# A change to a kernel

A Trainium2 kernel in raw Bass. Each change is traced through the code before it is run; then its result is given, and at the end why.

## The inputs

From the reference program:

~~~python
D_MODEL = 1024
BATCH = 1
SEQ = 512
DEPTH = 1
DEC_BATCH = 8
DEC_SEQ = 16
PAST_LEN = 512
CHUNK = 64
Q_BLOCK = 128
GDN_HEADS = 4
GDN_DK = 128
GDN_DV = 128
CONV_W = 4
DIFF_HEADS = 4
DIFF_DK = 64
DIFF_DV = 128
ROT_DIM = DIFF_DK // 4
ROPE_THETA = 500000.0
D_FF = 2816
EPS = 1e-6
GDN_QK = GDN_HEADS * GDN_DK
GDN_V = GDN_HEADS * GDN_DV
CONV_CH = 2 * GDN_QK + GDN_V
DIFF_QK = DIFF_HEADS * 2 * DIFF_DK
DIFF_V = DIFF_HEADS * DIFF_DV
MIX_WIDTH = GDN_V + DIFF_V
IN_SPLITS = [CONV_CH,
             CONV_CH + GDN_HEADS,
             CONV_CH + 2 * GDN_HEADS,
             CONV_CH + 2 * GDN_HEADS + GDN_V,
             CONV_CH + 2 * GDN_HEADS + GDN_V + DIFF_QK,
             CONV_CH + 2 * GDN_HEADS + GDN_V + 2 * DIFF_QK]
IN_COLS = IN_SPLITS[-1] + DIFF_V
kernel_name = 'hymba_gdn_diffattn_macaron_stream_step'
_drawn_inputs = setup_inputs
def setup_inputs(seed: int = 0) -> dict:
    key = jax.random.key(seed)
    ks = jax.random.split(key, 32)
    nrm = lambda i, shape, s: jax.random.normal(ks[i], shape, jnp.float32) * s
    dt = jnp.exp(jax.random.uniform(ks[9], (DEPTH, GDN_HEADS), jnp.float32, math.log(1e-3), math.log(1e-1)))
    return {
        'x_prompt': nrm(0, (BATCH, SEQ, D_MODEL), 1.0),
        'x_sample': nrm(1, (DEC_BATCH, DEC_SEQ, D_MODEL), 1.0),
        'cache_k': nrm(2, (DEPTH, DEC_BATCH, PAST_LEN, DIFF_HEADS, 2, DIFF_DK), 1.0),
        'cache_v': nrm(3, (DEPTH, DEC_BATCH, PAST_LEN, DIFF_HEADS, DIFF_DV), 1.0),
        'state_gdn': nrm(4, (DEPTH, DEC_BATCH, GDN_HEADS, GDN_DK, GDN_DV), 1.0),
        'state_conv': nrm(5, (DEPTH, DEC_BATCH, CONV_W - 1, CONV_CH), 1.0),
        'ffn1_norm': 1.0 + nrm(6, (DEPTH, D_MODEL), 0.02),
        'ffn1_w_gu': nrm(7, (DEPTH, D_MODEL, 2 * D_FF), D_MODEL ** -0.5),
        'ffn1_w_down': nrm(8, (DEPTH, D_FF, D_MODEL), D_FF ** -0.5),
        'mix_norm': 1.0 + nrm(10, (DEPTH, D_MODEL), 0.02),
        'w_in': nrm(11, (DEPTH, D_MODEL, IN_COLS), D_MODEL ** -0.5),
        'conv_w': nrm(12, (DEPTH, CONV_W, CONV_CH), CONV_W ** -0.5),
        'a_log': jnp.log(jax.random.uniform(ks[13], (DEPTH, GDN_HEADS), jnp.float32, 1.0, 16.0)),
        'dt_bias': dt + jnp.log(-jnp.expm1(-dt)),
        'gdn_out_norm': 1.0 + nrm(14, (DEPTH, GDN_DV), 0.02),
        'q_norm': 1.0 + nrm(15, (DEPTH, DIFF_DK), 0.02),
        'k_norm': 1.0 + nrm(16, (DEPTH, DIFF_DK), 0.02),
        'lambda_q': nrm(17, (DEPTH, 2, DIFF_DK), 0.1),
        'lambda_k': nrm(18, (DEPTH, 2, DIFF_DK), 0.1),
        'diff_out_norm': 1.0 + nrm(19, (DEPTH, DIFF_DV), 0.02),
        'w_out': nrm(20, (DEPTH, MIX_WIDTH, D_MODEL), MIX_WIDTH ** -0.5),
        'ffn2_norm': 1.0 + nrm(21, (DEPTH, D_MODEL), 0.02),
        'ffn2_w_gu': nrm(22, (DEPTH, D_MODEL, 2 * D_FF), D_MODEL ** -0.5),
        'ffn2_w_down': nrm(23, (DEPTH, D_FF, D_MODEL), D_FF ** -0.5),
    }
def setup_inputs(seed=0):
    import zlib
    import numpy as np
    out = dict(_drawn_inputs(seed))
    spreads = {}
    factors = {'ffn1_norm': 4.52,
     'gdn_out_norm': 8.0,
     'q_norm': 6.048,
     'lambda_q': 2.824,
     'lambda_k': 3.833,
     'diff_out_norm': 6.214,
     'ffn2_norm': 8.0}
    for name, (base, spread) in spreads.items():
        noise = np.random.default_rng([zlib.crc32(name.encode()), seed]).standard_normal(out[name].shape)
        drawn = base * np.exp(spread * noise) if base else spread * noise
        out[name] = __import__('jax').numpy.asarray(drawn.astype(out[name].dtype))
    for name, factor in factors.items():
        out[name] = (out[name] * factor).astype(out[name].dtype)
    return out
~~~

## The kernel

This version passes the check below. Parts that the changes do not touch are left out, as marked.

~~~python
import math
from contextlib import ExitStack
import numpy as np
import concourse.bass as bass
from concourse import mybir
F32 = mybir.dt.float32
F32R = mybir.dt.float32r
ALU = mybir.AluOpType
ACT = mybir.ActivationFunctionType
AX = mybir.AxisListType
P = 128
D = 1024
KT = D // P
PROMPT = 512
STREAMS, STEP = 8, 16
TOK = PROMPT + STREAMS * STEP
TT = TOK // P
# ... lines 18 to 20 left out
EPS = 1e-6
BANK = 512
ARENA = 16640
ARENA_END = 229368
IN_COLS = 3592
HEADS = 4
DK = 64
MAPS = 2
CONV_T = 12
# ... lines 30 to 43 left out
CONST, CONST_COLS = const_layout()
# ... lines 45 to 72 left out
        self.nc, self.at, self.end = nc, start, end
# ... lines 74 to 80 left out
def raw(t):
    return t.bitcast(F32)
def build(nc, io):
    ctx = ExitStack()
    sem = lambda name: ctx.enter_context(nc.semaphore(name))
    with ctx:
        keep = Region(nc, ARENA, ARENA_END)
        x_tok = keep.put("x_tok", [P, TT, D])
        h_at = keep.at
        hT_hi = keep.put("hT_hi", [P, KT, TOK], F32R)
        hT_lo = keep.put("hT_lo", [P, KT, TOK], F32R)
        h_end = keep.at
        gain_at = keep.at
        gain = keep.put("gain", [P, D])
        x_norm = keep.put("x_norm", [P, 2, D])
        sq_junk = keep.put("sq_junk", [P, D])
        scratch_end = keep.at
        stats = keep.put("stats", [P, 4, TT])
        consts = keep.put("consts", [P, CONST_COLS])
# ... lines 100 to 102 left out
        ident = const("ident")
# ... lines 104 to 127 left out
        wd[1][0] = nc.alloc_sbuf_tensor_at("wd10", [P, 2, BANK], F32, offset=over_ring.at) \
            if over_ring.at + 4096 <= ring_end else x_norm[:, 0, :].rearrange("p (a b) -> p a b", a=2)
# ... lines 130 to 136 stand in the diff
            def __init__(self, of, base):
                self.sem, self.base = of, base
            def __call__(self, n):
                return self.sem, self.base + n
        norm_sems = {n: sem(f"norm_{w}") for n, w in dict(
            sq="mean_square",
            var="inverse",
            rstd="root",
            xn="scaled",
# ... lines 146 to 152 stand in the diff
                self.sq, self.var, self.rstd, self.xn = (
                    Count(norm_sems[n], NORM_STEPS[n] * rounds) for n in ("sq", "var", "rstd", "xn"))
                self.tr, self.hi, self.lo = (
                    Count(norm_sems[n], NORM_STEPS[n] * r) for n in ("tr", "hi", "lo"))
        ffn_sems = {n: sem(f"ffn_{w}") for n, w in dict(
            hi="gate_up_hi", lo="gate_up_lo",
# ... lines 159 to 169 left out
        class Ffn:
            def __init__(self, r, norm):
# ... lines 172 to 174 left out
                (self.hi, self.lo, self.mm, self.silu, self.a, self.dhi, self.dlo, self.dmm,
                 self.out, self.res) = (Count(ffn_sems[n], FFN_STEPS[n] * r) for n in
# ... lines 177 to 241 stand in the diff
            return psum[b], psum[b + 1]
        def ffn_sync(sp, s, w_gu, w_down, before=None):
            gu = w_gu.rearrange("(k p) c -> p k c", p=P)
            def load(j, slot):
                for which in range(2):
                    sp.dma_start(raw_gu[:, slot, which],
                                 gu[:, :, bass.ds(which * FF + j * P, P)]).then_inc(s.w[slot].sem, 16)
# ... lines 249 to 257 left out
            with sp.Fori(1, FT // 2) as pair:
                j = 2 * pair
                for slot in range(2):
                    sp.wait_ge(*s.lo(2 * (j + slot) - 2))
# ... lines 262 to 272 left out
        def gu_split_act(act, s, j, slot):
            act.wait_ge(*s.w[slot](16 * (j - slot) + 32))
            for which in range(2):
                nc.scalar.activation(gu_hi[:, slot, which], raw_gu[:, slot, which],
                                     ACT.Copy).then_inc(s.hi.sem, 1)
        def gu_split_dve(dve, s, j, slot):
            for which in range(2):
                dve.wait_ge(*s.hi(2 * j + which + 1))
                nc.vector.tensor_tensor(gu_lo[:, slot, which], raw_gu[:, slot, which],
                                        raw(gu_hi[:, slot, which]), ALU.subtract)\
                    .then_inc(s.lo.sem, 1)
        def ffn_act(act, s):
# ... lines 285 to 307 left out
            act.wait_ge(*s.lo(2 * FT))
# ... lines 309 to 313 left out
            for half in range(2):
                for c, (a, b) in enumerate(CH):
# ... lines 316 to 329 left out
                    with act.Fori(a // 2, b // 2) as pair:
                        j = 2 * pair
# ... lines 332 to 338 stand in the diff
                for part in range(2):
                    dve.wait_ge(*s.silu(2 * j + part + 1))
                    nc.vector.tensor_tensor(aT[:, j, part * HALF:(part + 1) * HALF],
                                            silu_gate[:, slot, part * HALF:(part + 1) * HALF],
                                            u[part][:, 0:HALF], ALU.mult).then_inc(s.a.sem, 1)
            gu_split_dve(dve, s, 1, 1)
            hidden(0, 0)
            with dve.Fori(1, FT // 2) as pair:
                j = 2 * pair
                gu_split_dve(dve, s, j, 0)
                hidden(j - 1, 1)
                gu_split_dve(dve, s, j + 1, 1)
                hidden(j, 0)
            def down_split(half, c, j, slot):
                a, _ = CH[c]
                n = 2 * (half * FT + j)
                dve.wait_ge(*s.dhi(n + 1))
                nc.vector.tensor_tensor(a_lo[:, slot, :], aT[:, j, :], raw(a_hi[:, slot, :]),
                                        ALU.subtract).then_inc(s.dlo.sem, 1)
                dve.wait_ge(*s.dhi(n + 2))
                nc.vector.tensor_tensor(wd_lo[:, slot, :], wd[half][c][:, j - a, :],
                                        raw(wd_hi[:, slot, :]), ALU.subtract).then_inc(s.dlo.sem, 1)
            down_split(0, 0, 0, 0)
            hidden(FT - 1, 1)
            down_split(0, 0, 1, 1)
            for half in range(2):
                for c, (a, b) in enumerate(CH):
                    if half == 0 and c == 0:
                        continue
                    with dve.Fori(a // 2, b // 2) as pair:
                        j = 2 * pair
                        for slot in range(2):
                            down_split(half, c, j + slot, slot)
# ... lines 372 to 378 stand in the diff
            cols = x_tok[:, t, half * BANK:(half + 1) * BANK]
            nc.vector.scalar_tensor_tensor(cols, psum[(half * TT + t) % 8], 0.5, cols,
                                           ALU.mult, ALU.add).then_inc(s.res.sem, 1)
# ... lines 382 to 386 left out
        def ffn_pe(pe, s):
# ... lines 388 to 396 left out
            pe.wait_ge(*s.n.lo(2 * TT))
            for slot in range(2):
                pe.wait_ge(*s.lo(2 * slot + 2))
                gate_up(slot, slot)
            with pe.Fori(1, FT // 2) as pair:
                j = 2 * pair
                for slot in range(2):
                    pe.wait_ge(*s.lo(2 * (j + slot) + 2))
# ... lines 405 to 448 left out
        q_tok = mixm.put("q_tok", [P, TT, BANK])
# ... lines 450 to 478 left out
        Rm, nwT, u_sb, S_p = (g2.put(n, H4) for n in "Rm nwT u_sb S_p".split())
        tx_at = g2.at
        Tm, Xm = g2.put("Tm", H4), g2.put("Xm", H4)
# ... lines 482 to 487 left out
        qd_exp = [wide("qd_exp0", ge_at), wide("qd_exp1", tx_at)]
        S_s = [g2.put("S_s0", [P, STREAMS, P]), wide("S_s1", ARENA)]
        w_exp = [g2.put("w_exp0", [P, STREAMS, P]), wide("w_exp1", ARENA + 4096)]
# ... lines 491 to 501 left out
        V_c = [V_c, nc.alloc_sbuf_tensor_at("V_c1", [P, 4, BANK], F32, offset=v_at)]
        V_n = [a2.put("V_n0", [STEP, BANK]), a1.put("V_n1", [STEP, BANK])]
        p_at = a2.at
        pr = a2.put("pr", [P, 2, BANK])
        ps = nc.alloc_sbuf_tensor_at("ps", [P, PAST + STEP], F32, offset=p_at)
# ... lines 507 to 513 stand in the diff
        o_hi = wout.put("o_hi", [P, 2, BANK], F32R)
        o_lo = wout.put("o_lo", [P, 2, BANK], F32R)
        mn, on = Norm(1), Norm(2)
        N = {n: sem(n) for n in """
# ... lines 518 to 523 left out
            scaled pooled tr_scaled act_T kbT_ready diff decay_exp decay kk masked ct r0 t0 t0c x_mm
            x_copied level_mm level_upd w_mm nw u_mm u_copied o_mm o_copied S_ready S_stored
            exp_ready zero_exp u4_mm ue_ready o4_mm oc4 ss_ready gls
# ... lines 527 to 533 stand in the diff
        s_K = [sem(f"k_cache_loaded{i}") for i in range(2)]
        s_V = [sem(f"v_cache_loaded{i}") for i in range(2)]
        s_ss_in = [sem(f"stream_state_loaded{i}") for i in range(2)]
        s_ss_out = [sem(f"stream_state_stored{i}") for i in range(2)]
        x_mid = nc.dram_tensor("x_mid", [TOK, D], F32, kind="Internal").ap()
        w_in = io["w_in"][0].rearrange("(k p) c -> p k c", p=P)
        w_out = io["w_out"][0].rearrange("(k p) c -> p k c", p=P)
        V = nc.vector
# ... lines 542 to 548 left out
        def conv_sync(sp):
            rows = conv_rows[:]
            sp.wait_ge(*f1.res(2 * TT))
            sp.dma_start(rows[0:24, :], io["state_conv"][0].rearrange("b w c -> (b w) c"))\
                .then_inc(N["conv_rows_loaded"], 16)
            sp.dma_start(rows[24:28, :], io["conv_w"][0]).then_inc(N["conv_rows_loaded"], 16)
# ... lines 555 to 558 left out
            sp.wait_ge(*mn.lo(2 * TT))
            for dst, src in ((gdn_gain[:], io["gdn_out_norm"].to_broadcast([P, P])),
# ... lines 561 to 568 left out
                sp.dma_start(dst, src).then_inc(N["params_loaded"], 16)
            sp.dma_start(x_mid[0:PROMPT, :].rearrange("(t p) c -> p t c", p=P), x_tok[:, 0:4, :])\
                .then_inc(N["x_spilled"], 16)
            sp.dma_start(x_mid[PROMPT:TOK, :], x_tok[:, 4, :]).then_inc(N["x_spilled"], 16)
# ... lines 573 to 576 left out
                    load(j + slot, slot)
            sp.wait_ge(N["conv_lo"], CONV_T - 1)
# ... lines 579 to 586 stand in the diff
                sp.dma_start(raw_b[:, hg % 2],
                             w_in[:, 4 * kh:4 * kh + 4, Z_COL + BANK * g:Z_COL + BANK * (g + 1)])\
                    .then_inc(s_gw[hg % 2], 16)
            sp.wait_ge(N["qk_done"], 4)
            sp.wait_ge(N["group_evac"], 3 * TT)
            for name, dims, src in (("k", "(h m d)", k_tok), ("v", "(h d)", v_tok)):
                row = dims[1:-1]
                sp.dma_start(io[f"{name}_prompt"][0, 0].rearrange(f"(t p) {row} -> p t {dims}", p=P),
                             src[:, 0:4, :]).then_inc(N["kv_stored"], 16)
                sp.dma_start(io[f"{name}_sample"][0].rearrange(f"b s {row} -> (b s) {dims}"),
                             src[:, 4, :]).then_inc(N["kv_stored"], 16)
        def conv_act(act):
# ... lines 599 to 602 left out
            def pad(j, slot):
                act.wait_ge(N["conv_product"], j + 1)
                a, b = psum[2 * slot], psum[2 * slot + 1]
                x = xp[:, slot, :]
                for dst, src in ((x[:, 3:3 + HALF], a[:, 0:HALF]),
# ... lines 608 to 610 left out
                    nc.scalar.activation(dst, src, ACT.Copy).then_inc(N["conv_padded"], 1)
# ... lines 612 to 618 left out
            with act.Fori(1, CONV_T // 2) as pair:
                j = 2 * pair
                act.wait_ge(N["conv_product"], j - 1)
# ... lines 622 to 693 left out
        def conv_pe(pe):
# ... lines 695 to 699 left out
            def product(j, slot):
# ... lines 701 to 706 left out
                last.then_inc(N["conv_product"], 1)
            pe.wait_ge(*mn.lo(2 * TT))
# ... lines 709 to 717 left out
            pe.wait_ge(N["conv_lo"], CONV_T + 1)
            pe.wait_ge(N["conv_padded"], 3 * (CONV_T - 1))
            product(CONV_T, 0)
            pe.wait_ge(N["conv_sum"], 11 * CONV_T)
            for i in range(3):
                for c in range(4):
                    last = nc.tensor.transpose(psum[5 + i][0:27, c * P:(c + 1) * P],
                                               tail[:, 4 * i + c, :], ident)
                last.then_inc(N["tail_transposed"], 1)
        GROUPS = (1, 2, 3, 0)
        def group_act(act):
            def split(n):
# ... lines 730 to 735 stand in the diff
                m = i * TT + t
                if m < 2:
                    act.wait_ge(N["conv_sum"], 11 * CONV_T)
                else:
                    act.wait_ge(N["row_sums"], m - 1)
                act.wait_ge(N["group_evac"], m + 1)
                nc.scalar.activation(sq_rows[m % 2][:], (q_tok, k_tok)[i][:, t, :], ACT.Square)\
                    .then_inc(N["row_squares"], 1)
# ... lines 744 to 765 left out
        def evac(act, i, t):
            act.wait_ge(N["group_step"], (i + 1) * KT)
# ... lines 768 to 960 left out
        def gate_act(act):
# ... lines 962 to 972 left out
            for dst, src in ((G_EC, G_CUM), (G_ER, G_E), (G_ET, G_TOT)):
                nc.scalar.activation(gt(dst), gt(src), ACT.Exp).then_inc(N["gate_act"], 1)
# ... lines 975 to 992 left out
        LV = [7, 7, 7, 7, 4]
        CTB = [sum(LV[:t]) for t in range(TT + 1)]
        UPB = [sum(2 * (v - 1) - 1 for v in LV[:t]) for t in range(TT + 1)]
        XB = [sum(v - 1 for v in LV[:t]) for t in range(TT + 1)]
        b4 = lambda bank: psum[bank].rearrange("p (h d) -> p h d", d=P)
        hc = lambda h: slice(h * P, (h + 1) * P)
        def gdn_dve(dve, t):
# ... lines 1000 to 1003 left out
            V.tensor_tensor(Xm[:], k4, f(G_RK), ALU.mult).then_inc(N["scaled"], 1)
            V.tensor_tensor(CT[1][:], k4, f(G_KB), ALU.mult).then_inc(N["scaled"], 1)
# ... lines 1006 to 1011 stand in the diff
            dve.wait_ge(N["tr_scaled"], 5 * t + 5)
            V.tensor_tensor(ET[:], b4(6), f(G_CUM), ALU.subtract).then_inc(N["diff"], 1)
# ... lines 1014 to 1020 left out
            dve.wait_ge(N["kk"], 2 * t + 1)
            V.tensor_tensor(LT[:], b4(7), ET[:], ALU.mult).then_inc(N["masked"], 1)
            dve.wait_ge(N["kk"], 2 * t + 2)
            V.tensor_tensor(QKT[:], b4(5), ET[:], ALU.mult).then_inc(N["masked"], 1)
            yield
            dve.wait_ge(N["ct"], CTB[t] + 1)
            V.tensor_tensor(Rm[:], over(ident, HEADS), CT[0][:], ALU.subtract).then_inc(N["r0"], 1)
            yield
# ... lines 1029 to 1044 stand in the diff
            dve.wait_ge(N["u_mm"], t + 1)
            V.tensor_copy(u_sb[:], b4(5)).then_inc(N["u_copied"], 1)
# ... lines 1047 to 1049 left out
            for h in range(HEADS):
                V.scalar_tensor_tensor(S_p[:, h, :], S_p[:, h, :], gates[:, G_ET, t, h:h + 1],
                                       psum[7][:, hc(h)], ALU.mult, ALU.add)\
# ... lines 1053 to 1058 stand in the diff
            act.wait_ge(N["tr_scaled"], 5 * t + 3)
            nc.scalar.activation(qnT[:], b4(7), ACT.Copy).then_inc(N["act_T"], 1)
            act.wait_ge(N["tr_scaled"], 5 * t + 4)
            nc.scalar.activation(qdT[:], b4(5), ACT.Copy).then_inc(N["act_T"], 1)
            yield
            act.wait_ge(N["diff"], 2 * t + 2)
            if t == 4:
                nc.scalar.activation(gls[:], b4(6)[:, :, STEP - 1::STEP], ACT.Exp)\
                    .then_inc(N["gls"], 1)
# ... lines 1068 to 1074 stand in the diff
                act.wait_ge(N["x_mm"], XB[t] + l)
                nc.scalar.activation(Xm[:], b4(7), ACT.Copy).then_inc(N["x_copied"], 1)
                yield
                yield
            act.wait_ge(N["w_mm"], t + 1)
            nc.scalar.activation(nwT[:], b4(7), ACT.Copy, scale=-1.0).then_inc(N["nw"], 1)
            yield
            if t < 4:
                yield
                act.wait_ge(N["o_mm"], 2 * t + 1)
                nc.scalar.activation(tok[:, t, 0:4, :], b4(6), ACT.Copy).then_inc(N["o_copied"], 1)
                yield
        def gdn_pool(pool, t):
# ... lines 1088 to 1097 left out
            for i in range(LV[t]):
                if i == 2:
                    pool.wait_ge(N["r0"], t + 1)
                if i >= 3:
                    pool.wait_ge(N["x_mm"], XB[t] + i - 2)
# ... lines 1103 to 1108 stand in the diff
                    pe.wait_ge(N["o_copied"], t)
                if i == 2 and t:
                    pe.wait_ge(N["S_ready"], 4 * t + 1)
                for h in range(HEADS):
                    last = nc.tensor.transpose(psum[bank][:, hc(h)], src[:, h, :], ident)
# ... lines 1114 to 1131 left out
            last.then_inc(N["kk"], 1)
# ... lines 1133 to 1136 left out
            last.then_inc(N["kk"], 1)
            yield
            yield
            pe.wait_ge(N["r0"], t + 1)
# ... lines 1141 to 1144 left out
            last.then_inc(N["t0"], 1)
            yield
            n = LV[t] - 1
            for l in range(1, n + 1):
                pe.wait_ge(N["ct"], CTB[t] + l + 1)
# ... lines 1150 to 1169 stand in the diff
            pe.wait_ge(N["pooled"], 3 * t + 1)
            for h in range(HEADS):
                last = nc.tensor.matmul(psum[7][:, hc(h)], kbg[:, h, :], Rm[:, h, :], start=True,
                                        stop=True)
            last.then_inc(N["w_mm"], 1)
# ... lines 1175 to 1203 left out
        def streams_pool(pool):
            st = io["state_gdn"][0]
            def load(h):
                if h >= 2:
                    pool.wait_ge(s_ss_out[h % 2], 16 * (h // 2))
# ... lines 1209 to 1215 stand in the diff
                pool.dma_start(io["gdn_sample"][0][:, h].rearrange("b k v -> k b v"),
# ... lines 1217 to 1248 left out
        def streams_act(act):
            yield
            for h in range(HEADS):
                yield
                act.wait_ge(N["o4_mm"], h + 1)
                nc.scalar.activation(tok[:, 4, h, :], psum[6][:, hc(h)], ACT.Copy)\
# ... lines 1255 to 1265 stand in the diff
                dve.wait_ge(N["zero_exp"], 2 * s + 2)
                if h >= 2:
                    dve.wait_ge(N["o4_mm"], h - 1)
                V.tensor_copy(diag(w_exp[s]), nwT[:, h, :].rearrange("p (b s) -> p b s", s=STEP))\
# ... lines 1270 to 1274 left out
            for h in range(HEADS):
                S = S_s[h % 2]
# ... lines 1277 to 1279 left out
                V.tensor_copy(u_sb[:, h, :], psum[6][:, hc(h)]).then_inc(N["ue_ready"], 1)
# ... lines 1281 to 1288 left out
                for half in range(2):
                    part = S[:, 4 * half:4 * half + 4, :]
# ... lines 1291 to 1312 left out
                V.tensor_tensor(zt, zt, o, ALU.mult).then_inc(N["og_done"], 1)
# ... lines 1314 to 1543 left out
        def cache_act(act):
# ... lines 1545 to 1551 left out
            def probs(b):
# ... lines 1553 to 1555 left out
                nc.scalar.activation(ps[:], psum_flat[:, 0:PAST + STEP], ACT.Exp, bias=soft[:, 10:11],
                                     scale=DK ** -0.5, accum_out=soft[:, 11:12])\
# ... lines 1558 to 1586 left out
        def cache_dve(dve):
# ... lines 1588 to 1615 left out
            for b in range(STREAMS):
# ... lines 1617 to 1627 left out
                if b + 1 < STREAMS:
                    combine(b + 1)
                yield
        OUT_TILES = [range(0, 4), range(4, 5)]
        def diff_out_act(act, part):
# ... lines 1633 to 1642 stand in the diff
            nc.scalar.activation(gates[:, G_SSQ, a:b], gates[:, G_SSK, a:b], ACT.Sqrt)\
                .then_inc(N["od_act"], 1)
            for t in tiles:
                yield
        def diff_out_dve(dve, part):
            tiles = OUT_TILES[part]
            a, b = tiles[0], tiles[-1] + 1
            n = (0, 8)[part]
            g = lambda i: gates[:, i, a:b]
# ... lines 1652 to 1658 stand in the diff
            yield
            dve.wait_ge(N["od_act"], (5, 7)[part])
            link(dve, "od_chain", n + 4, V.tensor_scalar(g(G_E), g(G_SSQ), 1.0 - LAM_INIT, None,
                                                         ALU.mult))
            for t in tiles:
                o = q_tok[:, t, :].rearrange("p (h d) -> p h d", d=P)
                link(dve, "od_chain", n + 5 + t - a, V.tensor_tensor(
                    o, o, bc(gates[:, G_E, t, :], P), ALU.mult))
                V.tensor_tensor(o, o, over(diff_gain[:], HEADS), ALU.mult).then_inc(N["od_done"], 1)
                yield
        def wout_pool(pool):
            pool.wait_ge(N["og_done"], TT)
# ... lines 1671 to 1676 left out
            pool.dma_start(x_tok[:, 4, :], x_mid[PROMPT:TOK, :]).then_inc(N["x_back"], 16)
        def wout_sync(sp):
            sp.wait_ge(N["kt_mm"], 4 * STREAMS)
            sp.wait_ge(N["spv_mm"], STREAMS)
            sp.dma_start(raw_o[1][:], w_out[:, :, BANK:D]).then_inc(s_wo[1], 16)
# ... lines 1682 to 1698 stand in the diff
                if n == KT + 1:
# ... lines 1700 to 1715 stand in the diff
                    if k == 0 and half == 1 and (TT + t) % 8 < TT:
# ... lines 1717 to 1723 stand in the diff
        def attention_steps(eng, groups, heads, prompt, cache):
            yield from groups(eng)
# ... lines 1726 to 1739 left out
        def by_turns(attention, delta):
# ... lines 1741 to 1746 left out
            finish(delta)
        def finish(steps):
            for _ in steps:
                pass
# ... lines 1751 to 1762 stand in the diff
            conv_sync(sp)
            cache_sync(sp)
            wout_sync(sp)
            ffn_sync(sp, f2, io["ffn2_w_gu"][0], io["ffn2_w_down"][0], N["wo_res"])
            sp.wait_ge(*f2.res(2 * TT))
# ... lines 1768 to 1773 left out
        def _(pool):
            pool.wait_ge(N["tail_rows"], 3)
            pool.dma_start(io["conv_prompt"][0, 0], conv_out[0:3, :]).then_inc(N["tail_stored"], 16)
# ... lines 1777 to 1779 left out
            for t in range(TT):
                gdn_pool(pool, t)
                if t == 3:
                    pool.wait_ge(N["S_ready"], 17)
                    pool.dma_start(io["gdn_prompt"][0, 0].rearrange("h k v -> k h v"), S_p[:])\
                        .then_inc(N["S_stored"], 16)
            streams_pool(pool)
            wout_pool(pool)
# ... lines 1788 to 1794 stand in the diff
            conv_act(act)
# ... lines 1796 to 1825 stand in the diff
            pe.wait_ge(s_const, 16)
            norm_pe(pe, f1.n)
            ffn_pe(pe, f1)
            norm_pe(pe, mn)
# ... lines 1830 to 1837 stand in the diff
INPUTS = """x_prompt x_sample cache_k cache_v state_gdn state_conv ffn1_norm ffn1_w_gu ffn1_w_down
    mix_norm w_in conv_w a_log dt_bias gdn_out_norm q_norm k_norm lambda_q lambda_k diff_out_norm
    w_out ffn2_norm ffn2_w_gu ffn2_w_down""".split()
OUTPUTS = {
    "y_prompt": (1, PROMPT, D), "y_sample": (STREAMS, STEP, D),
# ... lines 1843 to 1847 left out
def kernel(**inputs):
# ... lines 1849 to 1851 left out
    arrays, io = {}, {}
    consts, rotary = constants()
    for name, a in [(n, inputs[n]) for n in INPUTS] + [("consts", consts), ("rotary", rotary)]:
        a = np.ascontiguousarray(a)
        arrays[name] = a
        io[name] = nc.dram_tensor(name, a.shape, mybir.dt.from_np(a.dtype), kind="ExternalInput").ap()
    for name, shape in OUTPUTS.items():
        io[name] = nc.dram_tensor(name, shape, F32, kind="ExternalOutput").ap()
# ... lines 1860 to 1862 left out
~~~

## The check

Each version is built for the chip and then run in the instruction-level simulator with its race detector on. The run must end, and the outputs must be finite and agree with the reference within bounds. A version can fail by a data race, a semaphore race, a deadlock, NaN or inf, wrong values, a read of memory that it has not written, or a refusal by the build. The simulator fills memory that was never written with NaN and refuses most reads of bytes that still belong to an earlier tile.

## Change 1, to the kernel above

~~~diff
--- before.py
+++ after.py
@@ -130,7 +130,7 @@
         psum_all = ctx.enter_context(nc.psum_tensor("psum_all", [P, 8, BANK], F32))
         psum = [psum_all[:, i, :] for i in range(8)]
         s_const = sem("const_loaded")
-        s_x = sem("x_loaded")
+        s_x = [sem(f"x_loaded{i}") for i in range(4)]
         s_gain = [sem(f"gain_loaded{i}") for i in range(3)]
         s_y = sem("y_stored")
         class Count:
@@ -146,7 +146,7 @@
             tr="transposed",
             hi="hi",
             lo="lo").items()}
-        NORM_STEPS = dict(sq=TT, var=2, rstd=1, xn=TT, tr=2 * TT, hi=2 * TT, lo=2 * TT)
+        NORM_STEPS = dict(sq=TT, var=2 * TT, rstd=TT, xn=TT, tr=2 * TT, hi=2 * TT, lo=2 * TT)
         class Norm:
             def __init__(self, r):
                 rounds = r - (r == 3)
@@ -177,65 +177,95 @@
                                         "hi lo mm silu a dhi dlo dmm out res".split())
         f1, f2 = Ffn(0, Norm(0)), Ffn(1, Norm(3))
         def norm_act(act, s, x_ready, ahead=lambda act: None):
-            for t in range(TT):
+            def square(t):
                 x_ready(act, t)
                 if t:
                     act.wait_ge(*s.sq(t))
                 nc.scalar.activation(sq_junk[:], x_tok[:, t, :], ACT.Square,
                                      accum_out=stats[:, 0, t:t + 1]).then_inc(s.sq.sem, 1)
-            act.wait_ge(*s.var(2))
-            nc.scalar.activation(stats[:, 2, :], stats[:, 1, :], ACT.Sqrt).then_inc(s.rstd.sem, 1)
+            def root(t):
+                act.wait_ge(*s.var(2 * t + 2))
+                nc.scalar.activation(stats[:, 2, t:t + 1], stats[:, 1, t:t + 1], ACT.Sqrt)\
+                    .then_inc(s.rstd.sem, 1)
+            square(0)
+            square(1)
+            root(0)
+            square(2)
+            root(1)
+            square(3)
+            root(2)
+            split_act(act, s, 0, 2)
+            square(4)
+            root(3)
+            split_act(act, s, 2, 4)
+            root(4)
             ahead(act)
-            split_act(act, s)
-        def split_act(act, s):
-            for n in range(2 * TT):
+            split_act(act, s, 4, 2 * TT)
+        def norm_bank(n):
+            return 2 + n % 4
+        def split_act(act, s, first, end):
+            for n in range(first, end):
                 t, half = n // 2, n % 2
                 act.wait_ge(*s.tr(n + 1))
                 nc.scalar.activation(
                     hT_hi[:, 4 * half:4 * half + 4, t * P:(t + 1) * P],
-                    psum[n % 4].rearrange("p (k c) -> p k c", k=4), ACT.Copy).then_inc(s.hi.sem, 1)
-        def norm_dve(dve, s, ahead=lambda dve: None):
-            dve.wait_ge(*s.sq(TT))
-            nc.vector.tensor_scalar(stats[:, 3, :], stats[:, 0, :], 1.0 / D, EPS, ALU.mult,
-                                    ALU.add).then_inc(s.var.sem, 1)
-            dve.wait_ge(*s.var(1))
-            nc.vector.reciprocal(stats[:, 1, :], stats[:, 3, :]).then_inc(s.var.sem, 1)
-            dve.wait_ge(*s.rstd(1))
+                    psum[norm_bank(n)].rearrange("p (k c) -> p k c", k=4), ACT.Copy).then_inc(s.hi.sem, 1)
+        def norm_dve(dve, s, gain_ready, residual=lambda t: None, ahead=lambda dve: None):
+            def inverse(t):
+                dve.wait_ge(*s.sq(t + 1))
+                nc.vector.tensor_scalar(stats[:, 3, t:t + 1], stats[:, 0, t:t + 1], 1.0 / D, EPS,
+                                        ALU.mult, ALU.add).then_inc(s.var.sem, 1)
+                dve.wait_ge(*s.var(2 * t + 1))
+                nc.vector.reciprocal(stats[:, 1, t:t + 1], stats[:, 3, t:t + 1])\
+                    .then_inc(s.var.sem, 1)
             def scale(t):
+                dve.wait_ge(*s.rstd(t + 1))
                 if t >= 2:
                     dve.wait_ge(*s.tr(2 * (t - 1)))
                 nc.vector.scalar_tensor_tensor(x_norm[:, t % 2, :], x_tok[:, t, :],
                                                stats[:, 2, t:t + 1], gain[:], ALU.mult,
                                                ALU.mult).then_inc(s.xn.sem, 1)
+            residual(0)
+            residual(1)
+            inverse(0)
+            residual(2)
+            inverse(1)
+            dve.wait_ge(gain_ready, 16)
             scale(0)
-            for t in range(TT):
-                if t + 1 < TT:
-                    scale(t + 1)
-                if t == 2:
-                    ahead(dve)
-                split_dve(dve, s, t)
+            residual(3)
+            inverse(2)
+            scale(1)
+            residual(4)
+            split_dve(dve, s, 0)
+            inverse(3)
+            scale(2)
+            split_dve(dve, s, 1)
+            inverse(4)
+            scale(3)
+            ahead(dve)
+            split_dve(dve, s, 2)
+            scale(4)
+            split_dve(dve, s, 3)
+            split_dve(dve, s, 4)
         def split_dve(dve, s, t):
-            if True:
-                for half in range(2):
-                    n = 2 * t + half
-                    dve.wait_ge(*s.hi(n + 1))
-                    cols = (slice(None), slice(4 * half, 4 * half + 4), slice(t * P, (t + 1) * P))
-                    nc.vector.tensor_tensor(
-                        hT_lo[cols], psum[n % 4].rearrange("p (k c) -> p k c", k=4),
-                        raw(hT_hi[cols]), ALU.subtract).then_inc(s.lo.sem, 1)
-        def norm_pe(pe, s, src=lambda t, c: x_norm[:, t % 2, c:c + P], ready=None):
+            for half in range(2):
+                n = 2 * t + half
+                dve.wait_ge(*s.hi(n + 1))
+                cols = (slice(None), slice(4 * half, 4 * half + 4), slice(t * P, (t + 1) * P))
+                nc.vector.tensor_tensor(
+                    hT_lo[cols], psum[norm_bank(n)].rearrange("p (k c) -> p k c", k=4),
+                    raw(hT_hi[cols]), ALU.subtract).then_inc(s.lo.sem, 1)
+        def norm_pe(pe, s):
             for n in range(2 * TT):
                 t, half = n // 2, n % 2
-                if ready is not None:
-                    ready(pe, t, half)
-                elif half == 0:
+                if half == 0:
                     pe.wait_ge(*s.xn(t + 1))
                 if n >= 4:
                     pe.wait_ge(*s.lo(n - 3))
                 for k in range(4):
                     c = (4 * half + k) * P
-                    last = nc.tensor.transpose(psum[n % 4][:, k * P:(k + 1) * P],
-                                               src(t, c), ident)
+                    last = nc.tensor.transpose(psum[norm_bank(n)][:, k * P:(k + 1) * P],
+                                               x_norm[:, t % 2, c:c + P], ident)
                 last.then_inc(s.tr.sem, 1)
         def bank_pair(which, slot):
             b = 4 * slot + 2 * which
@@ -332,7 +362,7 @@
                         for slot in range(2):
                             act.wait_ge(*s.dmm(half * (FT - 1) + j + slot - 1))
                             down_split(half, c, j + slot, slot)
-        def ffn_dve(dve, s):
+        def ffn_dve(dve, s, finish=True):
             def hidden(j, slot):
                 dve.wait_ge(*s.mm(2 * j + 2))
                 u = bank_pair(1, slot)
@@ -372,7 +402,7 @@
                     if half == 1 and c == 0:
                         for t in range(TT):
                             residual(dve, s, 0, t)
-            for t in range(TT):
+            for t in range(TT if finish else 0):
                 residual(dve, s, 1, t)
         def residual(dve, s, half, t):
             dve.wait_ge(*s.out(half * TT + t + 1))
@@ -507,7 +537,8 @@
         Cm = nc.alloc_sbuf_tensor_at("Cm", [P, P], F32, offset=p_at + 3072)
         pT = a1.put("pT", [P, BANK])
         pTn = a2.put("pTn", [STEP, P])
-        od_sq = nc.alloc_sbuf_tensor_at("od_sq", [P, TT, BANK], F32, offset=h_at)
+        od_sq = nc.alloc_sbuf_tensor_at("od_sq", [P, 4, BANK], F32, offset=h_at)
+        od_sq4 = nc.alloc_sbuf_tensor_at("od_sq4", [P, 1, BANK], F32, offset=d_at)
         raw_o = [nc.alloc_sbuf_tensor_at(f"raw_o{i}", [P, KT, BANK], F32, offset=at)
                  for i, at in enumerate((tok_at, k_at))]
         wout = Region(nc, d_end - 8192, d_end)
@@ -527,7 +558,7 @@
             og_chain og_act og_done
             qbd_zero qkT_mm qkT_copied sc_mm nmax probs pcomb p_tr p_copied pv_mm pv_copied att_chain
             kt_mm kt_copied ssc_mm s_nmax s_probs s_comb sp_mm sp_copied spv_mm
-            od_chain od_act od_done wo_hi wo_lo wo_step wo_res
+            od_chain od_act od_done wo_hi wo_lo wo_step wo_out wo_res
             """.split()}
         s_cvw = [sem(f"conv_loaded{i}") for i in range(2)]
         s_gw = [sem(f"group_loaded{i}") for i in range(2)]
@@ -579,8 +610,9 @@
             load(CONV_T, 0)
             for hg in range(8):
                 g, kh = GROUPS[hg // 2], hg % 2
-                if hg < 2:
+                if hg == 0:
                     sp.wait_ge(N["conv_lo"], CONV_T + 1)
+                elif hg == 1:
                     sp.wait_ge(N["conv_product"], CONV_T + 1)
                 else:
                     sp.wait_ge(N["group_lo"], 4 * (hg - 1))
@@ -730,6 +762,8 @@
                 act.wait_ge(s_gw[n // 4 % 2], 16 * (n // 8 + 1))
                 if n >= 2:
                     act.wait_ge(N["group_step"], n - 1)
+                else:
+                    act.wait_ge(N["conv_product"], CONV_T + 1)
                 nc.scalar.activation(b_hi[:, n % 2], raw_b[:, n // 4 % 2, n % 4], ACT.Copy)\
                     .then_inc(N["group_hi"], 1)
             def square(i, t):
@@ -1006,6 +1040,7 @@
             V.tensor_tensor(CT[0][:], q4, f(G_RQ), ALU.mult).then_inc(N["scaled"], 1)
             V.tensor_tensor(qd[:], q4, f(G_QD), ALU.mult).then_inc(N["scaled"], 1)
             V.tensor_copy(gbc[:], f(G_G)).then_inc(N["scaled"], 1)
+            yield
             dve.wait_ge(N["tr_scaled"], 5 * t + 2)
             V.tensor_copy(kbT[:], b4(6)).then_inc(N["kbT_ready"], 1)
             yield
@@ -1029,16 +1064,20 @@
             yield
             n = LV[t] - 1
             for l in range(1, n + 1):
+                u = UPB[t] + 2 * (l - 1)
+                if l > 1:
+                    dve.wait_ge(N["t0"], XB[t] + l)
+                    V.tensor_copy(Rm[:], b4(6)).then_inc(N["level_upd"], 1)
                 yield
                 dve.wait_ge(N["level_mm"], XB[t] + l)
                 if l == 1:
                     dve.wait_ge(N["t0c"], t + 1)
-                    dve.wait_ge(N["r0"], t + 1)
                 else:
-                    dve.wait_ge(N["level_upd"], UPB[t] + 2 * (l - 1))
+                    dve.wait_ge(N["level_upd"], u)
                 if l < n:
                     V.tensor_tensor(Tm[:], Tm[:], b4(5), ALU.subtract).then_inc(N["level_upd"], 1)
-                V.tensor_tensor(Rm[:], Rm[:], b4(6), ALU.subtract).then_inc(N["level_upd"], 1)
+                else:
+                    V.tensor_tensor(Rm[:], Rm[:], b4(6), ALU.subtract).then_inc(N["level_upd"], 1)
                 yield
             yield
         def gdn_state_dve(dve, t):
@@ -1053,6 +1092,7 @@
                     .then_inc(N["S_ready"], 1)
             yield
         def gdn_act(act, t):
+            yield
             act.wait_ge(N["tr_scaled"], 5 * t + 1)
             nc.scalar.activation(knT[:], b4(5), ACT.Copy).then_inc(N["act_T"], 1)
             yield
@@ -1068,7 +1108,7 @@
             nc.scalar.activation(ET[:], ET[:], ACT.Exp).then_inc(N["decay_exp"], 1)
             yield
             yield
-            act.wait_ge(N["t0"], t + 1)
+            act.wait_ge(N["t0"], XB[t] + 1)
             nc.scalar.activation(Tm[:], b4(6), ACT.Copy).then_inc(N["t0c"], 1)
             yield
             for l in range(1, LV[t]):
@@ -1103,6 +1143,7 @@
                 nc.gpsimd.tensor_tensor(CT[i % 2][:], LT[:], over(const(f"lvl{LEVELS[i]}"), HEADS),
                                         ALU.mult).then_inc(N["ct"], 1)
         def gdn_pe(pe, t):
+            yield
             for i, (src, bank) in enumerate(((Xm, 5), (CT[1], 6), (CT[0], 7))):
                 pe.wait_ge(N["scaled"], 5 * t + i + 1)
                 if i == 1 and t:
@@ -1150,20 +1191,26 @@
                 if l == 1:
                     pe.wait_ge(N["t0c"], t + 1)
                 else:
-                    pe.wait_ge(N["level_upd"], UPB[t] + 2 * (l - 1))
+                    pe.wait_ge(N["level_upd"], UPB[t] + 2 * (l - 1) - 1)
                 for h in range(HEADS):
                     last = nc.tensor.matmul(psum[7][:, hc(h)], CT[l % 2][:, h, :], Tm[:, h, :],
                                             start=True, stop=True)
                 last.then_inc(N["x_mm"], 1)
+                if l > 1:
+                    for h in range(HEADS):
+                        last = nc.tensor.transpose(psum[6][:, hc(h)], Tm[:, h, :], ident)
+                    last.then_inc(N["t0"], 1)
                 yield
                 pe.wait_ge(N["x_copied"], XB[t] + l)
-                if l < n:
-                    for h in range(HEADS):
-                        nc.tensor.matmul(psum[5][:, hc(h)], Rm[:, h, :], Xm[:, h, :], start=True,
-                                         stop=True)
+                if l > 1:
+                    pe.wait_ge(N["level_upd"], UPB[t] + 2 * (l - 1))
                 for h in range(HEADS):
-                    last = nc.tensor.matmul(psum[6][:, hc(h)], Xm[:, h, :], Rm[:, h, :], start=True,
-                                            stop=True)
+                    if l < n:
+                        last = nc.tensor.matmul(psum[5][:, hc(h)], Rm[:, h, :], Xm[:, h, :],
+                                                start=True, stop=True)
+                    else:
+                        last = nc.tensor.matmul(psum[6][:, hc(h)], Xm[:, h, :], Rm[:, h, :],
+                                                start=True, stop=True)
                 last.then_inc(N["level_mm"], 1)
                 yield
             pe.wait_ge(N["level_upd"], UPB[t + 1])
@@ -1209,7 +1256,10 @@
                 pool.dma_start(S_s[h % 2][:], st[:, h].rearrange("b k v -> k b v"))\
                     .then_inc(s_ss_in[h % 2], 16)
             load(0)
-            pool.wait_ge(N["kk"], 10)
+            pool.wait_ge(N["w_mm"], 5)
+            for s in range(2):
+                nc.gpsimd.memset(w_exp[s][:], 0.0).then_inc(N["zero_exp"], 1)
+                nc.gpsimd.memset(qd_exp[s][:], 0.0).then_inc(N["zero_exp"], 1)
             load(1)
             for h in range(HEADS):
                 pool.wait_ge(N["ss_ready"], 3 * h + 3)
@@ -1255,11 +1305,6 @@
                     .then_inc(N["oc4"], 1)
                 yield
         def streams_dve(dve):
-            dve.wait_ge(N["level_upd"], UPB[5])
-            dve.wait_ge(N["w_mm"], 5)
-            for s in range(2):
-                V.memset(w_exp[s][:], 0.0).then_inc(N["zero_exp"], 1)
-                V.memset(qd_exp[s][:], 0.0).then_inc(N["zero_exp"], 1)
             dve.wait_ge(N["nw"], 5)
             def expand(h):
                 s = h % 2
@@ -1633,10 +1678,9 @@
             tiles = OUT_TILES[part]
             a, b = tiles[0], tiles[-1] + 1
             act.wait_ge(N["pv_copied"], (16, 17)[part])
-            if part:
-                act.wait_ge(N["spv_mm"], STREAMS)
             for t in tiles:
-                nc.scalar.activation(od_sq[:, t, :], q_tok[:, t, :], ACT.Square)\
+                nc.scalar.activation((od_sq, od_sq4)[part][:, t - a, :], q_tok[:, t, :],
+                                     ACT.Square)\
                     .then_inc(N["od_act"], 1)
             yield
             act.wait_ge(N["od_chain"], (3, 3 + 4 + 4)[part])
@@ -1652,7 +1696,7 @@
             dve.wait_ge(N["od_act"], (4, 6)[part])
             link(dve, "od_chain", n + 1, V.tensor_reduce(
                 g(G_RQ).rearrange("p t h -> p (t h)"),
-                od_sq[:, a:b].rearrange("p t (h d) -> p (t h) d", d=P), AX.X, ALU.add))
+                (od_sq, od_sq4)[part][:].rearrange("p t (h d) -> p (t h) d", d=P), AX.X, ALU.add))
             link(dve, "od_chain", n + 2, V.tensor_scalar(g(G_RK), g(G_RQ), 1.0 / P, EPS, ALU.mult,
                                                          ALU.add))
             V.reciprocal(g(G_SSK), g(G_RK)).then_inc(N["od_chain"], 1)
@@ -1682,17 +1726,53 @@
             sp.wait_ge(N["od_done"], TT)
             sp.wait_ge(N["og_done"], TT)
             sp.dma_start(gain[:], io["ffn2_norm"].to_broadcast([P, D])).then_inc(s_gain[2], 16)
+        BEHIND = {0: range(TT, TT + 3), 1: range(TT + 3, 2 * TT)}
+        def out_bank(n):
+            return n if n < TT else TT + (n - TT) % 3
+        def out_hT(which, n):
+            half, t = n // TT, n % TT
+            return which[:, 4 * half:4 * half + 4, t * P:(t + 1) * P]
+        def out_pe(pe, n):
+            half, t = n // TT, n % TT
+            pe.wait_ge(N["od_done" if half else "og_done"], t + 1)
+            if n == TT - 1:
+                pe.wait_ge(N["pv_copied"], 17)
+            if n >= TT + 3:
+                pe.wait_ge(*on.lo(n - 2))
+            for k in range(4):
+                last = nc.tensor.transpose(psum[out_bank(n)][:, hc(k)],
+                                           (z, q_tok)[half][:, t, hc(k)], ident)
+            last.then_inc(on.tr.sem, 1)
+        def out_act(act, n):
+            act.wait_ge(*on.tr(n + 1))
+            nc.scalar.activation(out_hT(hT_hi, n), b4(out_bank(n)), ACT.Copy).then_inc(on.hi.sem, 1)
+        def out_dve(dve, n):
+            dve.wait_ge(*on.hi(n + 1))
+            V.tensor_tensor(out_hT(hT_lo, n), b4(out_bank(n)), raw(out_hT(hT_hi, n)),
+                            ALU.subtract).then_inc(on.lo.sem, 1)
         def wout_act(act):
+            for n in range(TT):
+                out_act(act, n)
             for n in range(2 * KT):
                 half, k = n // KT, n % KT
+                if n == 2:
+                    finish(diff_out_act(act, 1))
+                for m in BEHIND.get(n - 2, ()):
+                    out_act(act, m)
                 act.wait_ge(s_wo[half], 16)
                 if n >= 2:
                     act.wait_ge(N["wo_step"], n - 1)
                 nc.scalar.activation(o_hi[:, n % 2], raw_o[half][:, k, :], ACT.Copy)\
                     .then_inc(N["wo_hi"], 1)
         def wout_dve(dve):
+            for n in range(TT):
+                out_dve(dve, n)
             for n in range(2 * KT):
                 half, k = n // KT, n % KT
+                if n == 2:
+                    finish(diff_out_dve(dve, 1))
+                for m in BEHIND.get(n - 2, ()):
+                    out_dve(dve, m)
                 dve.wait_ge(N["wo_hi"], n + 1)
                 V.tensor_tensor(o_lo[:, n % 2], raw_o[half][:, k, :], raw(o_hi[:, n % 2]),
                                 ALU.subtract).then_inc(N["wo_lo"], 1)
@@ -1700,16 +1780,22 @@
                     dve.wait_ge(N["x_back"], 32)
                     for t in range(TT):
                         wout_residual(dve, 0, t)
-            for t in range(TT):
-                wout_residual(dve, 1, t)
         def wout_residual(dve, half, t):
-            dve.wait_ge(N["wo_step"], (half + 1) * KT)
+            if half == 0:
+                dve.wait_ge(N["wo_step"], KT)
+            else:
+                dve.wait_ge(N["wo_out"], t + 1)
             cols = x_tok[:, t, half * BANK:(half + 1) * BANK]
             V.tensor_tensor(cols, psum[(half * TT + t) % 8], cols, ALU.add).then_inc(N["wo_res"], 1)
         def wout_pe(pe):
-            pe.wait_ge(*on.lo(2 * TT))
+            for n in range(TT):
+                out_pe(pe, n)
             for n in range(2 * KT):
                 half, k = n // KT, n % KT
+                if n == 0:
+                    pe.wait_ge(*on.lo(TT))
+                elif n == KT // 2:
+                    pe.wait_ge(*on.lo(2 * TT))
                 pe.wait_ge(N["wo_lo"], n + 1)
                 for t in range(TT):
                     c = slice(t * P, (t + 1) * P)
@@ -1717,7 +1803,12 @@
                         pe.wait_ge(N["wo_res"], (TT + t) % 8 + 1)
                     last = three(psum[(half * TT + t) % 8], hT_hi[:, k, c], hT_lo[:, k, c],
                                  o_hi[:, n % 2], o_lo[:, n % 2], k == 0, k == KT - 1)
-                last.then_inc(N["wo_step"], 1)
+                    if n == 2 * KT - 1:
+                        last.then_inc(N["wo_out"], 1)
+                if n < 2 * KT - 1:
+                    last.then_inc(N["wo_step"], 1)
+                for m in BEHIND.get(n, ()):
+                    out_pe(pe, m)
         s_wo = [sem(f"w_out_loaded{i}") for i in range(2)]
         psum_flat = psum_all[:].rearrange("p b c -> p (b c)")
         gls = small.put("stream_decay", [P, HEADS, STREAMS])
@@ -1751,12 +1842,14 @@
         block = ctx.enter_context(nc.Block())
         @block.sync
         def _(sp):
-            sp.dma_start(x_tok[:, 0:4, :], io["x_prompt"][0].rearrange("(t p) c -> p t c", p=P))\
-                .then_inc(s_x, 16)
+            x_in = io["x_prompt"][0].rearrange("(t p) c -> p t c", p=P)
+            sp.dma_start(x_tok[:, 0, :], x_in[:, 0, :]).then_inc(s_x[0], 16)
+            sp.dma_start(x_tok[:, 1:3, :], x_in[:, 1:3, :]).then_inc(s_x[1], 16)
+            sp.dma_start(gain[:], io["ffn1_norm"].to_broadcast([P, D])).then_inc(s_gain[0], 16)
+            sp.dma_start(x_tok[:, 3, :], x_in[:, 3, :]).then_inc(s_x[2], 16)
+            sp.dma_start(consts[:], io["consts"]).then_inc(s_const, 16)
             sp.dma_start(x_tok[:, 4, :], io["x_sample"].rearrange("b s c -> (b s) c"))\
-                .then_inc(s_x, 16)
-            sp.dma_start(consts[:], io["consts"]).then_inc(s_const, 16)
-            sp.dma_start(gain[:], io["ffn1_norm"].to_broadcast([P, D])).then_inc(s_gain[0], 16)
+                .then_inc(s_x[3], 16)
             ffn_sync(sp, f1, io["ffn1_w_gu"][0], io["ffn1_w_down"][0])
             sp.wait_ge(*f1.mm(2 * FT))
             sp.dma_start(gain[:], io["mix_norm"].to_broadcast([P, D])).then_inc(s_gain[1], 16)
@@ -1788,7 +1881,7 @@
             pool.wait_ge(N["tail_stored"], 32)
         @block.scalar
         def _(act):
-            norm_act(act, f1.n, lambda e, t: e.wait_ge(s_x, 32) if t == 0 else None,
+            norm_act(act, f1.n, lambda e, t: e.wait_ge(s_x[(0, 1, 1, 2, 3)[t]], 16),
                      lambda e: gu_split_act(e, f1, 0, 0))
             ffn_act(act, f1)
             norm_act(act, mn, lambda e, t: e.wait_ge(*f1.res(6 + t)))
@@ -1796,30 +1889,23 @@
             by_turns(attention_steps(act, group_act, qkT_act, att_act, cache_act),
                      delta_steps(act, tok_act, gate_act, gdn_act, None, streams_act,
                                  gdn_out_act, diff_out_act))
-            finish(diff_out_act(act, 1))
-            split_act(act, on)
             wout_act(act)
             norm_act(act, f2.n, lambda e, t: e.wait_ge(N["wo_res"], 6 + t),
                      lambda e: gu_split_act(e, f2, 0, 0))
             ffn_act(act, f2)
         @block.vector
         def _(dve):
-            dve.wait_ge(s_gain[0], 16)
-            norm_dve(dve, f1.n, lambda e: gu_split_dve(e, f1, 0, 0))
-            ffn_dve(dve, f1)
-            dve.wait_ge(s_gain[1], 16)
-            norm_dve(dve, mn)
+            norm_dve(dve, f1.n, s_gain[0], ahead=lambda e: gu_split_dve(e, f1, 0, 0))
+            ffn_dve(dve, f1, finish=False)
+            norm_dve(dve, mn, s_gain[1], lambda t: residual(dve, f1, 1, t))
             dve.wait_ge(*mn.lo(2 * TT))
             conv_dve(dve)
             by_turns(attention_steps(dve, group_dve, qkT_dve, att_dve, cache_dve),
                      delta_steps(dve, tok_dve, gate_dve, gdn_dve, gdn_state_dve, streams_dve,
                                  gdn_out_dve, diff_out_dve))
-            finish(diff_out_dve(dve, 1))
-            for t in range(TT):
-                split_dve(dve, on, t)
             wout_dve(dve)
-            dve.wait_ge(s_gain[2], 16)
-            norm_dve(dve, f2.n, lambda e: gu_split_dve(e, f2, 0, 0))
+            norm_dve(dve, f2.n, s_gain[2], lambda t: wout_residual(dve, 1, t),
+                     lambda e: gu_split_dve(e, f2, 0, 0))
             ffn_dve(dve, f2)
         @block.tensor
         def _(pe):
@@ -1830,8 +1916,6 @@
             conv_pe(pe)
             by_turns(attention_steps(pe, group_pe, qkT_pe, att_pe, cache_pe),
                      delta_steps(pe, tok_pe, gate_pe, gdn_pe, gdn_state_pe, streams_pe))
-            norm_pe(pe, on, lambda t, c: (z if c < BANK else q_tok)[:, t, c % BANK:c % BANK + P],
-                    lambda e, t, half: e.wait_ge(N["od_done" if half else "og_done"], t + 1))
             wout_pe(pe)
             norm_pe(pe, f2.n)
             ffn_pe(pe, f2)
~~~

### Trace

1. Hunks in order.
- `s_x` becomes four semaphores; `NORM_STEPS` gets `var=2*TT`, `rstd=TT`.
- `norm_act`/`norm_dve`/`norm_pe` run tile by tile, in PSUM banks 2 to 5.
- `ffn_dve(finish=False)` moves the second-half residuals into the norm.
- `od_sq` shrinks to four tiles; `od_sq4` is new at `d_at`; semaphore `wo_out` is new.
- `raw_b` loads and the first `b_hi` writes get other waits.
- `gdn_dve`, `gdn_act` and `gdn_pe` gain a yield each; the level loop transposes `Tm` instead of updating `Rm` by matmul; `t0` and `level_upd` are recounted.
- The `zero_exp` memsets move to Pool.
- `diff_out` part 1 and the output transposes move into `wout_*`, in banks 0 to 7.
- Input DMAs are split, and the callers follow.

2. Can the new norm order stall? ACT runs square 0, square 1, root 0, square 2, root 1, square 3, root 2, split 0-1, square 4, root 3, split 2-3, root 4. For `mn`, square 1 needs `res(7)`, and DVE runs `residual(0)`, `residual(1)` before `inverse(0)`, which needs `sq(1)`. Square 3 needs `residual(3)`, after `scale(0)`, which needs `rstd(1)` from root 0. `split_dve(0)` needs hi(2), which ACT gives after root 2 and so after `inverse(2)`; DVE has that behind it. `inverse(4)` needs square 4, which waits for `residual(4)`. Root 4 needs var(10), from `inverse(4)`. The tail is `scale(4)`, needing tr(6), then `split_dve(3)`; PE reaches n=5 with `lo(2)`, and n=8 with xn(5) and lo(5). Every item finds its producer earlier.

3. Do the counts for the next rounds agree? Per norm, var gets 10, rstd 5, sq 5. `on` (r=2) does no sq, var or rstd, and Norm(3) has `rounds` 2. Its tr/hi/lo base is 30, so `on` must add 10 each; `out_pe`, `out_act` and `out_dve` cover n=0..4 and `BEHIND` 5..9. The bases hold.

4. Do the norm transposes hit residual banks? `psum[(half * TT + t) % 8]` with half 1 gives banks 5, 6, 7, 0, 1. Only bank 5 is shared with 2..5: n=3 waits `xn(2)`, after `scale(1)`, which DVE issued after `residual(0)`. The chain through `res(6)`, square 0, root 0 and `rstd` gives a semaphore order. The read of residual-written `x_tok` by `scale` is ordered by that same chain.

5. Input loads: tiles 0; 1-2; 3; 4 map to `s_x[(0, 1, 1, 2, 3)[t]]`, each at 16. DVE inherits arrival through `sq`; `gain_ready` guards the gain; PE still waits `s_const`.

6. The level loop. `Tm` is the transpose of `Rm`; bank 5 receives Rmᵀ·Xm, and the old bank 6 update Xmᵀ·Rm is its transpose. Copying `Tm`ᵀ into `Rm` therefore reproduces the old value; at l=n the old update remains. Counts for n=6: level 1 adds one, each of levels 2..6 adds a copy and an update, 11 in total, and `UPB` has 2·6−1=11. `t0` adds 1+5=6, matching `XB`. At l=2 PE waits 1 (`Tm` updated), DVE copies after t0=2, PE then waits 2. At l=6 the waits are 9 and 10, and the last update makes 11. For t=4, n=3: 5, also agreed.

7. PSUM and overwrite hazards there. Bank 6 at l=2 held the first t0, copied before `t0c`, which PE waited for at l=1; later copies are covered by the `2(l-1)` wait. Bank 5 is rewritten after the update that read it. `Rm` is overwritten at l only after DVE's wait for `level_mm` at l−1; `Tm` only after `level_mm` l, behind its transpose on PE. The DVE copy sits in the same turn as PE's transposes, and all three engines gained one leading yield, so turns stay aligned; the turn code itself is left out.

8. Can Pool clear live memory? `qd_exp1` lies on `Tm`/`Xm`. Pool waits `w_mm` 5; PE reaches that after `level_upd` `UPB[5]`, so it carries the history DVE had at the old memsets. Pool itself also waited `S_ready` 17. Order w0, qd0, w1, qd1 satisfies `2 * s + 2`. An fp32 SBUF memset is legal on GpSimd by the skill.

9. Group loads: `raw_b[0]` now starts after `conv_lo` 13 without `conv_product` 13. Does it cover operands of the last product? Its placement is left out. Raw weights would be finished at `conv_lo`; `raw_b[1]` and `b_hi` keep the product wait. Open, without a printed conflict.

10. Output stage on `hT`. `out_act(0)` writes over `od_sq`: is the part 0 reduce done? ACT itself waited `od_chain` 3 in part 0, and the reduce is link 1. Cache operands above h_at+8192 (`spv_mm` used to guard them): `out_act(1)` reaches byte 8704, but `tr(2)` comes after PE's spv matmuls in program order, and the Trainium skill's TensorE page has matmuls complete in order. `od_sq4` is written after tr(5), hence after `og_done` 5 and `pv_copied` 17; what else sits at `d_at` is not printed.

11. Banks and turns there. n=0..4 take banks 0..4, and the accumulators in 0..4 start after `on.lo(5)`. n=5,6,7 take 5,6,7; n=8 reuses 5 after lo(6), n=9 reuses 6 after lo(7). PE k=4 waits lo(10), which DVE finishes at its n=3, needing `wo_hi` 2 at most before that. PE n=9 needs `od_done` 5, from part 1 at DVE n=2; ACT runs its share at n=2 before any `wo_step` wait. No cycle. Half 1 uses banks 5..7 after lo(10). `od_act` runs 5, then 6 and 7, matching `(4, 6)` and `(5, 7)`.

12. `wo_step` ends at 15 and ACT needs at most 14; the half-1 residual waits `wo_out` t+1. `wo_res` 6 now precedes the later matmuls of n=15, but the next `hT` write waits for a PE transpose behind them. The `before` wait value of `ffn_sync` is left out.

13. Printed counts, banks and orders all close. The riskiest new access is the early `hT_hi` write over attention memory, closed by `act.wait_ge(*on.tr(n + 1))` and the `od_chain` wait. Hidden placements (`raw_b`, `d_at`, `before`) leave a race as the main residual risk. The forecast is a pass.

Verdict before the run: it passes the check (chance of passing: 72 in 100).

### Result

The version passed the check.

## Why change 1 passed

A near version failed with a data race:

~~~text
PsumBankConflict: PSUM bank conflict (core 0): PE WRITE(psum_all) and the earlier DVE READ(psum_all) both use PSUM bank 0, partitions 0-31, and nothing orders them: the earlier instruction is DVE instruction #215 and engine PE is only synchronized with DVE instructions through #214.
[cut]
~~~

From that version to this one:

~~~diff
--- before.py
+++ after.py
@@ -202,4 +202,6 @@
             ahead(act)
             split_act(act, s, 4, 2 * TT)
+        def norm_bank(n):
+            return 2 + n % 4
         def split_act(act, s, first, end):
             for n in range(first, end):
@@ -208,5 +210,5 @@
                 nc.scalar.activation(
                     hT_hi[:, 4 * half:4 * half + 4, t * P:(t + 1) * P],
-                    psum[n % 4].rearrange("p (k c) -> p k c", k=4), ACT.Copy).then_inc(s.hi.sem, 1)
+                    psum[norm_bank(n)].rearrange("p (k c) -> p k c", k=4), ACT.Copy).then_inc(s.hi.sem, 1)
         def norm_dve(dve, s, gain_ready, residual=lambda t: None, ahead=lambda dve: None):
             def inverse(t):
@@ -252,5 +254,5 @@
                 cols = (slice(None), slice(4 * half, 4 * half + 4), slice(t * P, (t + 1) * P))
                 nc.vector.tensor_tensor(
-                    hT_lo[cols], psum[n % 4].rearrange("p (k c) -> p k c", k=4),
+                    hT_lo[cols], psum[norm_bank(n)].rearrange("p (k c) -> p k c", k=4),
                     raw(hT_hi[cols]), ALU.subtract).then_inc(s.lo.sem, 1)
         def norm_pe(pe, s):
@@ -263,5 +265,5 @@
                 for k in range(4):
                     c = (4 * half + k) * P
-                    last = nc.tensor.transpose(psum[n % 4][:, k * P:(k + 1) * P],
+                    last = nc.tensor.transpose(psum[norm_bank(n)][:, k * P:(k + 1) * P],
                                                x_norm[:, t % 2, c:c + P], ident)
                 last.then_inc(s.tr.sem, 1)
~~~

The easiest place to break is the norm's transposes, now running while second-half residuals are still unread. Those residuals read `psum[(half * TT + t) % 8]`: with half 1, banks 5, 6, 7, 0, 1. DVE issues `scale(0)`, then `residual(3)` (bank 0), and later `residual(4)` (bank 1). PE starts n=0 after only `xn(1)`, which `scale(0)` raises.

`return 2 + n % 4` keeps PE in banks 2 to 5. Only bank 5 is shared; its reader, `residual(0)`, precedes `scale(0)`, and n=3 stands behind the `xn(2)` wait.

The near version used `psum[n % 4]`, so n=0 wrote bank 0. Its message says PE knows DVE only through #214 while #215 reads bank 0: likely `scale(0)` and `residual(3)`, adjacent in the code. The message names no lines. Bank 1 has the same gap under `residual(4)`; not run separately.

The deciding rule, that accesses by two engines to one bank and quadrant need an order, comes from the message and agrees with the Trainium skill's PSUM page. In the kernel before the change, `psum[n % 4]` was safe because `dve.wait_ge(*s.sq(TT))` and the loop over all `residual(dve, s, 1, t)` came before any scaling.

On a chip. No chip run of this version is shown, and a pass in the simulator leaves that open.

The trace in hindsight. The forecast was right. Step 4 decided it: it listed banks 5, 6, 7, 0, 1, found only bank 5 shared and placed `residual(0)` before `scale(1)`. It did not remark that old banks 0 and 1 would have collided.

Step 11 is false in "needing `wo_hi` 2 at most before that": DVE's pass n=2 ends with `dve.wait_ge(N["wo_hi"], n + 1)`, so 3 is needed. ACT's third increment stands behind `wo_step` 1, the part 1 `od_chain` links and the transposes n=5 to 7, all of which come without `wo_hi` 3, so there is still no cycle.

Step 7 is false in "all three engines gained one leading yield": `gdn_act` and `gdn_pe` did, but the new yield of `gdn_dve` stands after its `scaled` writes, before the wait for `tr_scaled` 5t+2.

Steps 7, 9, 10 and 12 leaned on left-out lines: the turn code, the place of `raw_b`, what lies at `d_at`, and the use of `before`. The pass settles those for the simulator only.

To carry over. When per-tile work is interleaved so that a consumer starts before all PSUM results are evacuated, list the banks still unread at the consumer's first wait and check that its own banks avoid them or are ordered behind their readers.
